# A change to a kernel

A Trainium2 kernel in raw Bass. Each change is traced through the code before it is run; then its result is given, and at the end why.

## The inputs

From the reference program:

~~~python
D_MODEL = 1024
BATCH = 1
SEQ = 512
DEPTH = 2
A_HEADS = 4
A_HEAD_DIM = 64
A_WIDTH = A_HEADS * 2 * A_HEAD_DIM
Q_BLOCK = 128
B_WIDTH = 512
B_GROUPS = 4
B_GROUP_DIM = B_WIDTH // B_GROUPS
B_CHUNK = 128
C_HEADS = 8
C_HEAD_DIM = 64
C_WIDTH = C_HEADS * C_HEAD_DIM
C_PATTERNS = ((128, 1), (512, 4), (2048, 16))
C_BLOCK = 128
N_BRANCH = 3
BRANCH_WIDTH = 512
IN_COLS = 4 * A_WIDTH + 3 * B_WIDTH + 4 * C_WIDTH + N_BRANCH * D_MODEL
ROPE_THETA = 500000.0
ROPE_FRAC = 4
EPS = 1e-6
HEAD_DIM = 64
GROUP_HEADS = 4
GROUP_WIDTH = GROUP_HEADS * HEAD_DIM
N_GROUPS = 4
MIX_WIDTH = N_GROUPS * GROUP_WIDTH
BLOCK = 128
NEG_INF = -1e30
FOX_H = GROUP_HEADS
FOX_BIAS_INIT = 3.0
MLA_H = GROUP_HEADS
MLA_Q_RANK = D_MODEL // 4
MLA_KV_RANK = D_MODEL // 8
MLA_NOPE = HEAD_DIM
MLA_ROPE = HEAD_DIM // 2
MLA_V = HEAD_DIM
ROPE_THETA_2 = 10000.0
SB_H = GROUP_HEADS
SWA_H = GROUP_HEADS
SWA_KV_H = 2
WINDOW = 128
D_FF = ((8 * D_MODEL + 767) // 768) * 256
ALPHA = (2.0 * DEPTH) ** 0.25
def setup_inputs(seed=0):
    out = dict(first_inputs(seed))
    for name, value in second_inputs(seed + 1).items():
        if name != "x":
            out[name + "_2"] = value
    return out
def setup_inputs(seed=0):
    import zlib
    import numpy as np
    out = dict(_drawn_inputs(seed))
    spreads = {}
    factors = {'lam_k1': 2.705,
     'lam_q2': 2.928,
     'subln_g': 3.949,
     'sgu_ln_g': 7.19,
     'sgu_ln_b': 8.0,
     'fox_b_f_2': 64.0,
     'mla_g_q_2': 8.0,
     'mla_g_kv_2': 7.242,
     'swa_sinks_2': 7.216,
     'mix_g_2': 5.257}
    for name, (base, spread) in spreads.items():
        noise = np.random.default_rng([zlib.crc32(name.encode()), seed]).standard_normal(out[name].shape)
        drawn = base * np.exp(spread * noise) if base else spread * noise
        out[name] = __import__('jax').numpy.asarray(drawn.astype(out[name].dtype))
    for name, factor in factors.items():
        out[name] = (out[name] * factor).astype(out[name].dtype)
    return out
~~~

## The kernel

This version passes the check below. Parts that the changes do not touch are left out, as marked.

~~~python
import math
from contextlib import ExitStack
import concourse.bass as bass
from concourse import mybir
F32 = mybir.dt.float32
F32R = mybir.dt.float32r
I32 = mybir.dt.int32
ALU = mybir.AluOpType
ACT = mybir.ActivationFunctionType
AX = mybir.AxisListType
DEPTH = 2
SEQ = 512
D = 1024
P = 128
NB = SEQ // P
KD = D // P
UNIT = 1024
RAW = 4
AHEAD = 2
EPS = 1e-6
LN_EPS = 1e-5
ALPHA = (2.0 * DEPTH) ** 0.25
NEG = -(2.0 ** 100)
HD = 64
B1_V = 0
B1_UZ = 4
B1_HEADS = 12
B1_GATE = 44
GATE_TURN = 4
B1_OUT = 80
B1_UNITS = 88
N_ATT = 8
N_A = 4
B2_PACKED = (("wq0",), ("wk",), ("wv",), ("cq0",), ("cq1",), ("wq1",), ("ckv",), ("kr",), ("uq0", "uqr", "uk0", "uv0"), ("sq0",),
             ("uq1", "uk1", "uv1"), ("gates",), ("sk0",), ("sv0",), ("sq1",), ("sk1",), ("sv1",),
             ("fq0",), ("fk0",), ("fv0",), ("fq1",), ("fk1",), ("fv1",))
GATES_AT = B2_PACKED.index(("gates",))
B2_RING = B2_PACKED[:GATES_AT] + B2_PACKED[GATES_AT + 1:]
B2_TILES = tuple(name for unit in B2_RING for name in unit)
B2_KT = {"uq0": 2, "uq1": 2, "uqr": 2, "uk0": 1, "uk1": 1, "uv0": 1, "uv1": 1}
B2_WO = len(B2_RING)
MIX_TILES = ((len(B2_TILES) + 1) // 2, len(B2_TILES) // 2)
FF_PARTS = (12, 10)
FF_FIRST = (0, FF_PARTS[0])
B2_FFN = B2_WO + 8
B2_PART = (B2_FFN, B2_FFN + 3 * FF_PARTS[0])
B2_UNITS = B2_FFN + 3 * sum(FF_PARTS)
C_IDENT, C_ONES, C_NTRI, C_NONES, C_ROPE1, C_ROPE2, C_UPPER = (P * i for i in range(7))
C_SEL = 7 * P
C_INV = C_SEL + 4 * P
C_KEEP = C_INV + 8
M_CAUSAL, M_STRICT = 0, P
M_MULT = 2 * P
M_WIDTH = M_MULT + SEQ
P1_NORM, P1_SUBLN, P1_LAM, P1_INIT, P1_KEEP = 0, 8, 9, 9 + 4 * HD, 10 + 4 * HD
P1_COLS = 11 + 4 * HD
P2_GQ, P2_GKV, P2_MIX, P2_BF, P2_SINK = 0, 2, 3, 11, 12
P2_GIN, P2_BIN, P2_G1, P2_B1 = 16, 24, 32, 40
P2_COLS = 48
COLS = max(P1_COLS, P2_COLS)
ROWP = 2048
class Steps:
    def __init__(self, eng, sem):
        self.eng, self.sem, self.n = eng, sem, 0
    def __call__(self, ins):
        ins.then_inc(self.sem, 1)
        self.n += 1
        return self.n
    def wait(self, value=None):
        self.eng.wait_ge(self.sem, self.n if value is None else value)
TOTAL1 = {"unit_done": B1_UNITS, "tile_out0": 20 + 3 * KD, "tile_out1": 20 + 3 * KD, "tok_ready": 3 * (NB - 1), "tok_out": 2 * NB,
          "r_ready": 16, "r_out": 16, "rot_loaded0": 64 * N_ATT, "rot_loaded1": 64 * N_ATT, "qk_ready": 2 * N_ATT, "qk_placed": 96 * N_ATT,
          "scores_ready": 64, "max_ready": 64, "probs_ready": 64, "probs_normed": 32, "t_ready": 48, "t_out": 48,
          "pv_done": 32, "o_out": N_ATT, "sq_ready": N_A, "rs_ready": N_A, "z_ready": 4 + N_ATT, "v_ready": NB,
# ... lines 75 to 81 stand in the diff
          "latent_ready": 3, "gu_ready": 22}
class Counts:
    def __init__(self, names, stage):
        self.names, self.ones, self.twos = names, min(stage, DEPTH), max(stage - DEPTH, 0)
    def __call__(self, sem, value):
        name = self.names.get(sem.num, "")
        return self.ones * TOTAL1.get(name, 0) + self.twos * TOTAL2.get(name, 0) + value
def program(nc, x_in, pos_in, const_in, mask_in, swa_in, rope2_in, col_in, w_in, row1_in,
            row2_in, out):
    ctx = ExitStack()
    with ctx:
        base = nc.sbuf_base
        top = [(base + 31) // 32 * 32]
        addr = {}
        def sb(name, shape, dt=F32, at=None):
            size = 4
            for s in shape[1:]:
                size *= s
            offset = top[0] if at is None else at
            addr[name] = offset
            if at is None:
                top[0] += (size + 31) // 32 * 32
            return nc.alloc_sbuf_tensor_at(name, shape, dt, offset=offset)
        names = {}
        def sem(name):
            made = ctx.enter_context(nc.semaphore(name))
            names[made.num] = name
            return made
        x = sb("x", [P, NB, D])
        h_hi = sb("h_hi", [P, KD, SEQ], F32R)
        h_lo = sb("h_lo", [P, KD, SEQ], F32R)
        raw_w = [sb(f"raw_w{s}", [P, UNIT]) for s in range(RAW)]
        w_lo = [sb(f"w_lo{s}", [P, UNIT], F32R, at=addr[f"raw_w{s}"]) for s in range(RAW)]
        w_hi = [sb(f"w_hi{s}", [P, UNIT], F32R) for s in range(RAW)]
        act_hi = sb("act_hi", [P, 12, SEQ], F32R)
        act_lo = sb("act_lo", [P, 12, SEQ], F32R)
        const = sb("const", [P, C_KEEP])
        ident_r = sb("ident_r", [P, P], F32R)
        sbmask = sb("sbmask", [P, P])
        sbmask_r = sb("sbmask_r", [P, P], F32R, at=addr["sbmask"])
        causal = sb("causal", [P, SEQ])
        mult = sb("mult", [P, SEQ])
        swa = sb("swa", [P, 4, 2 * P])
        cos = sb("cos", [P, SEQ])
        sin = sb("sin", [P, SEQ])
        rowp = sb("rowp", [P, ROWP])
        colp = sb("colp", [P, COLS])
        small = sb("small", [P, 64])
        ext = [sb(f"ext{i}", [P, SEQ]) for i in range(4)]
        junk = sb("junk", [P, D], at=addr["ext0"])
        shared = top[0]
        qs = [sb(f"qs{i}", [P, SEQ]) for i in range(2)]
        ks = [sb(f"ks{i}", [P, SEQ]) for i in range(2)]
        vs = [sb(f"vs{i}", [P, NB, P]) for i in range(2)]
        raw_t = [sb(f"raw_t{i}", [P, SEQ]) for i in range(2)]
        prob = [sb(f"prob{i}", [P, SEQ]) for i in range(2)]
        pn = [sb(f"pn{i}", [P, SEQ]) for i in range(2)]
        pT = [sb(f"pT{i}", [P, SEQ]) for i in range(2)]
        sz = [sb(f"sz{i}", [P, SEQ]) for i in range(2)]
        z_t = sb("z_t", [P, SEQ])
        nrm = sb("nrm", [P, SEQ])
        rope_a = sb("rope_a", [P, SEQ])
        rope_b = sb("rope_b", [P, SEQ])
        ytmp = sb("ytmp", [P, SEQ])
        rot_t = [sb(f"rot_t{i}", [P, SEQ], at=addr["swa"] + 4 * SEQ * i) for i in range(2)]
        hn = [sb(f"hn{tb}", [P, D], at=shared + 4 * D * (tb % 2) + 16 * D * (tb // 2)) for tb in range(NB)]
# ... lines 148 to 173 left out
        k_lo = [[sb(f"k_lo{2 * i + m}", [P, SEQ], F32R, at=at) for m, at in enumerate(pair)]
                for i, pair in enumerate(((addr["ks0"], addr["ks1"]), (addr["rope_b"], addr["const"] + 4 * C_SEL)))]
        q_lo = sb("q_lo", [P, SEQ], F32R, at=addr["qs0"])
        sq_tmp = rope_b
        sq_hi = sb("sq_hi", [P, SEQ], F32R, at=addr["rope_b"])
# ... lines 179 to 205 left out
        small_done = sem("small_done")
        unit_done = sem("unit_done")
        tile_out = [sem(f"tile_out{b}") for b in range(2)]
        tok_ready = sem("tok_ready")
        tok_out = sem("tok_out")
# ... lines 211 to 223 left out
        r_ready = sem("r_ready")
        r_out = sem("r_out")
        rot_loaded = [sem(f"rot_loaded{i}") for i in range(2)]
        rot_cleared = sem("rot_cleared")
        qk_ready = sem("qk_ready")
# ... lines 229 to 256 left out
        gate_in = sem("gate_in")
        key_placed = sem("key_placed")
# ... lines 259 to 301 left out
        def block_of(h, half, tb):
            return h[:, 4 * half:4 * half + 4, tb * P:(tb + 1) * P]
        def by_k(bank):
            return bank[:, :].rearrange("p (k t) -> p k t", t=P)
        def normed(e, tb, half):
            return (NB + 1) * e + tb + 1 + (half if tb == NB - 1 else 0) - 1 if e else tb + 1
        def place(e, tb, half):
            return 2 * NB * e + (2 * tb + half if e else NB * half + tb) + 1
        def entry_transpose(pe, e, tb, src, halves=(0, 1)):
# ... lines 311 to 316 left out
            for half in halves:
                if half and e and tb == NB - 1:
                    pe.wait_ge(norm_in, normed(e, tb, 1))
                for k in range(4):
                    last = nc.tensor.transpose(entry_banks(e, tb)[half][:, k * P:(k + 1) * P],
                                               src[:, (4 * half + k) * P:(4 * half + k + 1) * P], ident)
                last.then_inc(xt_ready, 1)
        def entry_hi(act, e, tb, halves=(0, 1)):
            for half in halves:
                act.wait_ge(xt_ready, place(e, tb, half))
                nc.scalar.activation(block_of(h_hi, half, tb), by_k(entry_banks(e, tb)[half]), ACT.Copy).then_inc(xt_hi, 1)
        def entry_lo(dve, e, tb, halves=(0, 1)):
            for half in halves:
                dve.wait_ge(xt_hi, place(e, tb, half))
                nc.vector.tensor_tensor(block_of(h_lo, half, tb), by_k(entry_banks(e, tb)[half]),
                                        block_of(h_hi, half, tb).bitcast(F32), ALU.subtract).then_inc(xt_lo, 1)
# ... lines 333 to 363 left out
        def tile_part(pe, n, b, before, ks, kt=KD, mov=None, at=0, done=unit_done):
# ... lines 365 to 404 left out
        def tok_unit(pe, n0, j, units, kts, st_hi, st_lo, before, banks=TOK):
            split_wait(pe, n0 + j)
            for tb in range(NB):
                if j == 0 and before:
                    pe.wait_ge(tok_out, before - NB + tb + 1)
                last = tok_block(n0 + j, j, tb, kts, st_hi, st_lo, banks)
                if j == units - 1 and tb < NB - 1:
                    last.then_inc(tok_ready, 1)
# ... lines 413 to 417 left out
        def tok_group_by_block(pe, n0, units, kts, st_hi, st_lo, before, operand, after, banks=TOK):
# ... lines 419 to 423 left out
        def tok_rest_by_block(pe, n0, units, kts, st_hi, st_lo, after, banks=TOK):
            for tb in range(NB):
# ... lines 426 to 431 left out
                if tb < NB - 1:
                    last.then_inc(tok_ready, 1)
                after(tb)
        def tok_wait(dve, before, tb, n_end):
            if tb < NB - 1:
                dve.wait_ge(tok_ready, before + tb + 1)
# ... lines 438 to 483 left out
        def masked_max(bank, mask, to, low):
            return nc.vector.tensor_tensor_reduce(out=to, in0=bank, in1=mask, scale=-1.0, scalar=3.0e38,
# ... lines 486 to 501 left out
        for step in range(STEPS):
            for half in range(2):
                PARTS[step, half], queue = queue[:QUOTA[step][half]], queue[QUOTA[step][half]:]
                ENDS[step, half] = [name for name, k in PARTS[step, half] if k == B2_KT.get(name, KD) - 1]
# ... lines 506 to 509 left out
        for n, unit in enumerate(B2_RING):
            at = 0
            for name in unit:
                WHERE[name] = (n, at)
                at += B2_KT.get(name, KD)
                before = sum(signal is small_done for signal, _ in DONE.values())
                DONE[name] = (unit_done, n + 1) if name == unit[-1] else (small_done, before + 1)
# ... lines 517 to 520 left out
        ROTATE2 = {5: "kr", 6: "qr"}
        GATE_STEP = 13
        rot2 = {"kr": rope_b, "qr": nrm}
# ... lines 524 to 526 left out
        assert len(R1) == TOTAL1["r_out"] and len(R2) == TOTAL2["r_out"]
        assert sum(signal is small_done for signal, _ in DONE.values()) == TOTAL2["small_done"]
# ... lines 529 to 539 left out
        def v_name(a):
            return "wv" if KIND[a] == SWA else f"{PREFIX[KIND[a]]}v{a % 2}"
        def v_of(a):
            return vw_t if KIND[a] == SWA else vs[a % 2]
        def head_of(a, m):
            i = a % 2
            return i + 2 * m if KIND[a] == SWA else 2 * i + m
        def first_key(a, qb):
            return max(0, qb - 1) * P if KIND[a] == SWA else 0
        def u_of(a, qb, m):
            return 8 * SOFTMAX[a] + 2 * qb + m
        def w_of(a, j):
            return 8 * (a - SB0) + 2 * j
        def banks(a, qb):
            if KIND[a] == SB:
                return (S, T)[qb % 2]
            return PT if a == N_ATT - 1 and qb % 2 == 0 else S
        def probs_at(a, qb):
            return sz if KIND[a] == FOX and qb % 2 else prob
        def sb_weights_at(j):
            return pT if j % 2 else (z_t, qr_t)
        def softplus_at(j):
            return pn if j % 2 else (rope_a, ext[3])
        def sums_of(a, j):
            return 6 * (a - SB0) + 2 * j
        WO_BANKS = ((*PT, S[0], R), (*T, O, S[1]))
        TAIL = STEPS - NB - 1
        assert not any(PARTS[step, half] for step in range(TAIL, STEPS) for half in range(2))
        OUT_FILL = {TAIL + 2: 0, TAIL + 3: 1}
        OUT_AT = (ext[0], ext[1], ext[0], ext[1], ext[0], ext[1], ext[3], rope_a)
        def step_before(a, qb, steps=1):
            return divmod(NB * a + qb - steps, NB) if NB * a + qb >= steps else None
        def is_sb(step):
            return step >= 0 and KIND[step // NB] == SB
        mla_scale = (HD + HD // 2) ** -0.5
        def sync_program(sp):
            def load(n):
                r = TURN[n]
                if r >= RAW:
                    sp.wait_ge(unit_done, RING[r - RAW] + 1)
                if n in KR_UNITS:
                    raw = raw_w[r % RAW][:, :].rearrange("p (k c) -> p k c", c=P)
                    gates = stored_at(n) - KR_AT + GATES_AT
                    for unit, cols in ((stored_at(n), slice(32, P)), (gates, slice(0, 32))):
                        sp.dma_start(raw[:, :, cols], w_in[unit, :, :].rearrange("p (k c) -> p k c", c=P)[:, :, cols]) \
                          .then_inc(raw_loaded[r % RAW], 16)
                    return
                sp.dma_start(raw_w[r % RAW][:, :], w_in[stored_at(n), :, :]).then_inc(raw_loaded[r % RAW], 16)
            def load_extra(e, freed):
                sp.wait_ge(unit_done, freed)
                for i in range(2):
                    n = FIRST_OF[e] + i
                    sp.dma_start(raw_of(n), w_in[stored_at(n), :, :]).then_inc(extra_loaded[i], 16)
            sp.dma_start(const[:, 0:2 * P], const_in[:, 0:2 * P]).then_inc(ident_loaded, 16)
            sp.dma_start(colp[:, :], col_in[0, :, :]).then_inc(cols_loaded, 16)
            for tb in range(NB):
                sp.dma_start(x[:, tb, :], x_in[tb * P:(tb + 1) * P, :]).then_inc(x_loaded[tb], 16)
                if tb < 2:
                    load(tb)
            load(2)
            load(3)
            sp.dma_start(cos[:, :].bitcast(I32), pos_in.partition_broadcast(P)).then_inc(pos_loaded, 16)
            sp.dma_start(const[:, C_INV:C_KEEP], const_in[:, C_INV:C_KEEP]).then_inc(inv_loaded, 16)
            sp.dma_start(const[:, 2 * P:C_SEL], const_in[:, 2 * P:C_SEL]).then_inc(params_loaded, 16)
            sp.dma_start(rowp[:, :], row1_in[0, :, :]).then_inc(rows_loaded, 16)
            sp.dma_start(causal[:, SEQ - P:SEQ], mask_in[:, M_CAUSAL:M_CAUSAL + P]).then_inc(masks_loaded, 16)
# ... lines 606 to 614 stand in the diff
                    for which, tile in enumerate("qk"):
                        if head_unit(tile, f) == n:
                            sp.wait_ge(tile_out[n % 2], at(tile_out[n % 2], before1(n) + 1))
                            exchange(rot_t[which], raw_t[which], which, HD, 8)
            def place1(at, n):
                for f in range(N_ATT):
                    for which, tile in enumerate("qk"):
                        if head_unit(tile, f) == n:
                            sp.wait_ge(qk_ready, at(qk_ready, 2 * f + which + 1))
                            for m in range(2):
                                own, other = slice(HD * m, HD * m + HD), slice(HD * (1 - m), HD * (2 - m))
                                dst = (k_two if which else q_two)[f % 2][m]
                                src = dst if which else q_lo
                                sp.dma_start(dst[other, :].bitcast(F32), src[own, :].bitcast(F32)).then_inc(qk_placed, 16)
                                if which:
                                    lo = k_lo[f % 2][m]
                                    sp.dma_start(lo[other, :].bitcast(F32), lo[own, :].bitcast(F32)).then_inc(qk_placed, 16)
            def exchange2(at, n):
                for which, (name, tile) in enumerate((("kr", "kr"), ("qr", "uqr"))):
                    if WHERE[tile][0] == n:
                        t = TILE[tile]
                        sp.wait_ge(tile_out[t % 2], at(tile_out[t % 2], t // 2 + 1))
                        exchange(rot2[name], raw_t[which], which, 32, 16, 0 if which else 32)
                        if which:
                            sp.wait_ge(qk_ready, at(qk_ready, 1))
                            sp.dma_start(z_t[0:32, :], z_t[32:64, :]).then_inc(key_placed, 16)
            for stage in range(2 * DEPTH):
                layer, n0 = stage % DEPTH, first_unit(stage)
                at = Counts(names, stage)
                for n in range(n0 if stage else RAW, first_unit(stage + 1)):
                    if n not in EXTRA:
                        load(n)
                    if stage < DEPTH:
                        if n == n0 + B1_OUT + 3:
                            load_extra(ENTRY1[1] if stage == 0 else ENTRY2[0], n0 + B1_OUT)
                        if n == n0 + B1_HEADS + RAW:
                            sp.wait_ge(rot_cleared, stage + 1)
                        exchange1(at, n - RAW - n0)
                        place1(at, n - RAW - 1 - n0)
                        if n == n0 + PARAMS1:
                            sp.dma_start(colp[:, :], col_in[stage + 1, :, :]).then_inc(cols_loaded, 16)
                            if stage + 1 < DEPTH:
                                sp.dma_start(rowp[:, :], row1_in[stage + 1, :, :]).then_inc(rows_loaded, 16)
                            else:
                                sp.dma_start(const[:, C_SEL:C_INV], const_in[:, C_SEL:C_INV]).then_inc(sel_loaded, 16)
                                sp.dma_start(swa[:, :, :], swa_in.rearrange("p (h c) -> p h c", h=4)).then_inc(swa_loaded, 16)
                                sp.dma_start(gain_row[:, :], row2_in[0, 0, :, 0:D]).then_inc(final_loaded, 16)
                                sp.dma_start(cos[:, :], rope2_in[0, :, :]).then_inc(rope2_loaded, 16)
                                sp.dma_start(sin[:, :], rope2_in[1, :, :]).then_inc(rope2_loaded, 16)
                        continue
                    exchange2(at, n - RAW - n0)
                    if n == n0 + B2_FFN:
                        sp.dma_start(ln_row[:, :], row2_in[layer, 1, :, :]).then_inc(ln_rows_loaded, 16)
                    elif n == n0 + B2_FFN + 2 and stage + 1 < 2 * DEPTH:
                        sp.dma_start(colp[:, :], col_in[stage + 1, :, :]).then_inc(cols_loaded, 16)
                    elif n == n0 + B2_WO + 4:
                        load_extra(ENTRY_FF[layer], n0 + B2_WO + 2)
                    elif n == first_unit(stage + 1) - 4 and stage + 1 < 2 * DEPTH:
                        load_extra(ENTRY2[layer + 1], n0 + B2_PART[1])
                    elif n == n0 + B2_FFN + 6:
                        sp.dma_start(ln_row[:, :], row2_in[layer, 2, :, :]).then_inc(ln_rows_loaded, 16)
            for tb in range(NB - 1):
                sp.wait_ge(final_ready, tb + 1)
                sp.dma_start(out[tb * P:(tb + 1) * P, :], x[:, tb, :]).then_inc(stored, 16)
            sp.wait_ge(final_ready, NB)
            sp.dma_start(out[(NB - 1) * P:NB * P, 0:SEQ], x[:, NB - 1, 0:SEQ]).then_inc(stored, 16)
# ... lines 681 to 711 left out
        def tensor_block1(pe, layer):
            at, n0, e = Counts(names, layer), layer * B1_UNITS, ENTRY1[layer]
            def v_block(j, tb):
# ... lines 715 to 720 left out
                elif j == NB - 1:
                    last.then_inc(tok_ready, 1)
# ... lines 723 to 763 left out
            def mix(g):
                pe.wait_ge(vb_ready, at(vb_ready, 2 * NB))
                if g:
                    pe.wait_ge(r_out, at(r_out, g))
# ... lines 768 to 770 left out
                last.then_inc(r_ready, 1)
            def tile1(n, half):
                tile_part(pe, n0 + n, n % 2, at(tile_out[n % 2], before1(n)), range(4 * half, 4 * half + 4))
            for g in range(4):
                for j in range(2):
                    for half in range(2):
                        tile1(B1_UZ + 2 * g + j, half)
                if g:
                    mix(g - 1)
            def v_transpose(f):
                n = head_unit("v", f)
                pe.wait_ge(tile_out[n % 2], at(tile_out[n % 2], before1(n) + 1))
                pe.wait_ge(r_out, at(r_out, R1["v", f]))
                for b in range(NB):
                    last = nc.tensor.transpose(R[:, b * P:(b + 1) * P], raw_t[0][:, b * P:(b + 1) * P], ident)
                last.then_inc(r_ready, 1)
            def sum_squares(a):
                pe.wait_ge(sq_ready, at(sq_ready, a + 1))
                pe.wait_ge(r_out, at(r_out, R1["sum", a]))
                nc.tensor.matmul(R[:, :], ones_r[:, :], act_hi[:, 9, :], start=True, stop=False)
                nc.tensor.matmul(R[:, :], ones_r[:, :], sq_lo[:, :], start=False, stop=True).then_inc(r_ready, 1)
# ... lines 792 to 815 left out
            def pv(a, qb):
                if qb == 0:
                    pe.wait_ge(r_out, at(r_out, R1["v", a] + 1))
# ... lines 819 to 829 left out
            def fill(a, qb, half):
                if fill_of(a, qb):
                    tile1(head_unit(*fill_of(a, qb)), half)
# ... lines 833 to 849 left out
            def gate_early(step):
                if step in GATE_EARLY:
                    if 0 in GATE_EARLY[step]:
                        pe.wait_ge(r_out, at(r_out, R1["v", LAST] + 1))
# ... lines 854 to 911 left out
            tok_group_by_block(pe, n0 + B1_OUT + 4, 4, KD, mrg_hi, mrg_lo, at(tok_out, NB), (merged, at(merged, 0)), after)
        def scalar_block1(act, st, layer):
# ... lines 914 to 936 left out
            else:
                cast_to(act, n0 + 1)
                for tb in range(NB):
                    act.wait_ge(tok_out, at(tok_out, tb - NB + 1))
# ... lines 941 to 953 left out
            for tb in range(NB):
                if tb < NB - 1:
                    act.wait_ge(tok_ready, at(tok_ready, tb + 1))
# ... lines 957 to 991 left out
            def raw_copy(tile, f):
                n = head_unit(tile, f)
                act.wait_ge(unit_done, n0 + n + 1)
                if tile == "q" and f:
                    act.wait_ge(r_ready, at(r_ready, R1["v", f - 1] + 1))
                elif tile == "k" and f:
                    act.wait_ge(qk_ready, at(qk_ready, 2 * f))
                elif tile == "v":
                    act.wait_ge(qk_ready, at(qk_ready, 2 * f + 1))
                nc.scalar.activation(raw_t[tile == "k"][:, :], PT[n % 2][:, :], ACT.Copy,
                                     scale=HD ** -0.5 if tile == "q" else 1.0).then_inc(tile_out[n % 2], 1)
            def v_copy(f):
                act.wait_ge(r_ready, at(r_ready, R1["v", f] + 1))
                if f >= 2:
                    act.wait_ge(pv_done, at(pv_done, 4 * (f - 1)))
                nc.scalar.activation(vs[f % 2][:, :, :], R[:, :].rearrange("p (b c) -> p b c", c=P), ACT.Copy) \
                  .then_inc(r_out, 1)
# ... lines 1009 to 1021 left out
            def output_rstd(a):
                act.wait_ge(r_ready, at(r_ready, R1["sum", a] + 1))
                nc.scalar.activation(nrm[:, :], R[:, :], ACT.Ln, scale=1.0 / P, bias=EPS).then_inc(r_out, 1)
                act.wait_ge(r_out, at(r_out, R1["sum", a] + 1))
# ... lines 1026 to 1096 left out
        def first_entry(dve, e, n, lam_dots):
# ... lines 1098 to 1101 left out
            def norm_half(tb, half):
                rms_scale(dve, e, tb, slice(SEQ * half, SEQ * (half + 1)), norm_in if half else first_half)
# ... lines 1104 to 1127 left out
        def vector_block1(dve, st, layer):
            at, n0, e = Counts(names, layer), layer * B1_UNITS, ENTRY1[layer]
            def residual(tb, c=1):
                if layer:
                    tok_wait(dve, at(tok_ready, (NB - 1) * (c - 2)), tb, n0)
                    cols = slice(c * SEQ, (c + 1) * SEQ)
                    nc.vector.tensor_tensor(x[:, tb, cols], x[:, tb, cols], TOK[tb][:, :], ALU.add).then_inc(tok_out, 1)
# ... lines 1135 to 1211 left out
            for g in range(4):
# ... lines 1213 to 1220 left out
                dve.wait_ge(r_ready, at(r_ready, g + 1))
                bias = rowp[:, 2 * SEQ + g * P:2 * SEQ + (g + 1) * P].unsqueeze(1).to_broadcast([P, NB, P])
                nc.vector.tensor_tensor(rope_a[:, :].rearrange("p (c t) -> p c t", c=NB),
                                        R[:, :].rearrange("p (c t) -> p c t", c=NB), bias, ALU.add).then_inc(r_out, 1)
                dve.wait_ge(r_out, at(r_out, g + 1))
# ... lines 1226 to 1234 left out
            def rotate(tile, f):
                which = "qk".index(tile)
                dve.wait_ge(rot_loaded[which], at(rot_loaded[which], 64 * (f + 1)))
                two = (k_two if which else q_two)[f % 2]
                if which or f:
                    dve.wait_ge(qk_ready, at(qk_ready, 2 * f + which))
# ... lines 1241 to 1248 left out
                if which:
# ... lines 1250 to 1255 left out
                    last.then_inc(qk_ready, 1)
                else:
                    nc.vector.tensor_tensor(q_lo[:, :], rope_a[:, :], two[0][:, :].bitcast(F32), ALU.subtract) \
                      .then_inc(qk_ready, 1)
# ... lines 1260 to 1358 left out
            for tb in range(NB):
                tok_wait(dve, at(tok_ready, NB - 1), tb, n0 + B1_OUT + 4)
                nc.vector.tensor_tensor(x[:, tb, 0:SEQ], x[:, tb, 0:SEQ], TOK[tb][:, :], ALU.add).then_inc(tok_out, 1)
        def tensor_block2(pe, layer):
# ... lines 1363 to 1374 left out
            def r_free(name):
                if R2[name]:
                    pe.wait_ge(r_out, at(r_out, R2[name]))
            def v_transpose(name):
# ... lines 1379 to 1382 left out
                last.then_inc(r_ready, 1)
            def sum_squares(name, squares):
# ... lines 1385 to 1392 left out
                last.then_inc(r_ready, 1)
            def operands_wait(a):
# ... lines 1395 to 1398 left out
                elif KIND[a] == MLA:
                    pe.wait_ge(qk_ready, at(qk_ready, 2))
                    pe.wait_ge(key_placed, at(key_placed, 16))
# ... lines 1402 to 1420 left out
            def scores(a, qb):
# ... lines 1422 to 1433 left out
                for m in range(2):
# ... lines 1435 to 1438 left out
                    elif kind == MLA:
                        r0 = HD * m + 32 * (a % 2)
                        r = slice(r0, r0 + 32)
                        nc.tensor.matmul(S[m][:, 0:nk], qr_t[r, block_q], z_t[r, 0:nk], start=False, stop=True,
                                         tile_position=(r0, 0)).then_inc(scores_ready, 1)
# ... lines 1444 to 1451 left out
            def v_wait(a):
                pe.wait_ge(r_out, at(r_out, R2[v_name(a)] + 1))
# ... lines 1454 to 1509 left out
            def fill(step, half):
                for name in dict.fromkeys(name for name, k in PARTS[step, half]):
                    part(name, [k for other, k in PARTS[step, half] if other == name])
# ... lines 1513 to 1526 left out
            for step in range(STEPS):
# ... lines 1528 to 1534 left out
                if step in OUT_FILL:
# ... lines 1536 to 1538 left out
                    pe.wait_ge(r_out, at(r_out, R2["fv1"] + 1))
# ... lines 1540 to 1567 left out
            for tb in range(NB):
                if tb == NB - 1:
                    pe.wait_ge(r_out, at(r_out, R2["e7"] + 1))
# ... lines 1571 to 1574 left out
            for tb in range(NB):
                last = tok_block(n0 + B2_WO + 4, 3, tb, KD, act_hi, act_lo, WO_BANKS[0])
                last.then_inc(tok_ready if tb < NB - 1 else unit_done, 1)
# ... lines 1578 to 1584 left out
            for hf in range(2):
# ... lines 1586 to 1593 left out
                for c in range(2):
# ... lines 1595 to 1597 left out
                    if hf and c:
                        tok_group_by_block(pe, at_unit, *args, at(tok_out, NB * g), operand, after_ff)
                    else:
                        tok_group(pe, at_unit, *args, at(tok_out, NB * g), operand)
        def scalar_block2(act, st, layer):
# ... lines 1603 to 1605 left out
            for tb in range(NB):
                if layer == 0:
                    act.wait_ge(tok_out, at(tok_out, tb - NB + 1))
# ... lines 1609 to 1623 left out
            def tile_copy(name):
                t = TILE[name]
                done_wait(name)
                if name == "uv0":
                    act.wait_ge(qk_ready, at(qk_ready, 1))
                elif name == "uv1":
                    act.wait_ge(qk_ready, at(qk_ready, 2))
# ... lines 1631 to 1635 left out
            def v_copy(name):
                act.wait_ge(r_ready, at(r_ready, R2[name] + 1))
# ... lines 1638 to 1641 left out
                nc.scalar.activation(dst, R[:, :].rearrange("p (b c) -> p b c", c=P), ACT.Copy).then_inc(r_out, 1)
            def rstd(name, dst, width):
                act.wait_ge(r_ready, at(r_ready, R2[name] + 1))
                nc.scalar.activation(dst[:, :], (S[1] if name == "e7" else R)[:, :], ACT.Ln, scale=1.0 / width, bias=EPS).then_inc(r_out, 1)
                act.wait_ge(r_out, at(r_out, R2[name] + 1))
# ... lines 1647 to 1702 left out
            def gate_log():
                act.wait_ge(gate_in, at(gate_in, 1))
# ... lines 1705 to 1760 left out
                ln_stat(act, st, LN1[layer], tb)
                if tb < 2:
                    entry_hi(act, ff, tb)
            entry_hi(act, ff, 2)
            entry_hi(act, ff, 3)
            for hf in range(2):
                units, tiles = n0 + B2_PART[hf], FF_PARTS[hf]
                done = [tiles_before + FF_FIRST[hf] for tiles_before in MIX_TILES]
                cast_to(act, units + 3)
                for j in range(tiles):
                    act.wait_ge(unit_done, units + 2 * j + 1)
                    act.wait_ge(tile_out[1], at(tile_out[1], done[1] + j))
                    nc.scalar.activation(nrm[:, :], PT[0][:, :], ACT.Silu).then_inc(tile_out[0], 1)
                    cast_to(act, units + 2 * j + 4)
        def ln_entry(dve, st, e, i, n, residual):
            split_to(dve, n)
            dve.wait_ge(ln_rows_loaded, 16 * (i + 1))
            for tb in range(NB):
                residual(tb)
                gained = ln_gain(st, i, tb)
                if tb == NB - 1:
                    st.wait(gained)
                    for c in range(2):
                        ln_scale(dve, i, tb, slice(SEQ * c, SEQ * (c + 1))).then_inc(norm_in, 1)
                    split_to(dve, n + 1)
                    entry_lo(dve, e, tb - 1)
                    continue
                if tb:
                    entry_lo(dve, e, tb - 1, (0,))
                st.wait(gained)
                ln_scale(dve, i, tb).then_inc(norm_in, 1)
                if tb:
                    entry_lo(dve, e, tb - 1, (1,))
            entry_lo(dve, e, 3)
            split_to(dve, n + 3)
        def residual_sum(dve, before, n_end, c, scale, tb, sums, banks=TOK):
            cols = slice(c * SEQ, (c + 1) * SEQ)
            tok_wait(dve, before, tb, n_end)
            acc = dict(accum_out=small[:, 2 * tb + c:2 * tb + c + 1]) if sums else {}
            nc.vector.scalar_tensor_tensor(out=x[:, tb, cols], in0=x[:, tb, cols], scalar=scale,
                                           in1=banks[tb][:, :], op0=ALU.mult, op1=ALU.add, **acc).then_inc(tok_out, 1)
        def centre(dve, done, tb):
            dve.wait_ge(tok_out, done)
            nc.vector.tensor_scalar(small[:, 52 + tb:53 + tb], small[:, 2 * tb:2 * tb + 1],
                                    small[:, 2 * tb + 1:2 * tb + 2], -1.0 / D, ALU.add, ALU.mult).then_inc(ln_centre, 1)
        def last_down(dve, layer):
            at, n_end, g = Counts(names, DEPTH + layer), first_unit(DEPTH + layer + 1), 5
            def one(tb):
                residual_sum(dve, at(tok_ready, (NB - 1) * g), n_end, 1, 1.0, tb, True)
                centre(dve, at(tok_out, NB * g + tb + 1), tb)
                dve.wait_ge(ln_centre, NB * LN2[layer] + tb + 1)
            return one
        def vector_block2(dve, st, layer):
            at, n0, e, ff = Counts(names, DEPTH + layer), first_unit(DEPTH + layer), ENTRY2[layer], ENTRY_FF[layer]
            def last_out(tb):
                tok_wait(dve, at(tok_ready, -(NB - 1)), tb, n0)
                nc.vector.tensor_tensor(x[:, tb, SEQ:D], x[:, tb, SEQ:D], TOK[tb][:, :], ALU.add).then_inc(tok_out, 1)
            if layer == 0:
                dve.wait_ge(final_loaded, 16)
                rms_entry(dve, e, n0, last_out)
            else:
                ln_entry(dve, st, e, LN2[layer - 1], n0, last_down(dve, layer - 1))
            dve.wait_ge(cols_loaded, 16 * (DEPTH + layer + 1))
            if layer == 0:
                dve.wait_ge(sel_loaded, 16)
                st(nc.vector.tensor_copy(sel_r[:, :], const[:, C_SEL:C_SEL + 4 * P]))
                dve.wait_ge(rope2_loaded, 32)
                st.wait(st(nc.vector.tensor_reduce(rot_sign, rope2, AX.X, ALU.add)))
                st(nc.vector.tensor_scalar(sin[:, :], sin[:, :], rot_sign, -1.0, ALU.mult, ALU.mult))
            for h in range(4):
                st(nc.vector.tensor_scalar(small[:, 48 + h:49 + h], colp[:, P2_SINK + h:P2_SINK + h + 1], -1.0, None, ALU.mult))
            st.wait()
            def row_max(a, qb, m):
                u, c = u_of(a, qb, m), 2 * qb + m
                nm = small[:, 24 + c:25 + c]
                nk = (qb + 1) * P - first_key(a, qb)
                dve.wait_ge(scores_ready, at(scores_ready, u + 1))
                if u >= 2:
                    dve.wait_ge(probs_normed, at(probs_normed, u // 2 - (KIND[a] == FOX and not is_sb(NB * a + qb - 1))))
                if (a, qb) == (SB0 + 2, 0):
                    dve.wait_ge(sb_sp, at(sb_sp, TOTAL2["sb_sp"]))
                elif (a, qb) == (SB0 + 2, 1):
                    dve.wait_ge(sb_cum, at(sb_cum, TOTAL2["sb_cum"]))
                mask = swa[:, head_of(a, m), 2 * P - nk:2 * P] if KIND[a] == SWA else causal[:, SEQ - nk:SEQ]
                top_ = masked_max(banks(a, qb)[m][:, 0:nk], mask, probs_at(a, qb)[m][:, 0:nk], nm)
                if KIND[a] != SWA:
                    top_.then_inc(max_ready, 1)
                    return
                st.wait(st(top_))
                h = head_of(a, m)
                nc.vector.tensor_tensor(nm, nm, small[:, 48 + h:49 + h], ALU.min).then_inc(max_ready, 1)
            def normalise(a, qb):
                u, nk = u_of(a, qb, 0), (qb + 1) * P - first_key(a, qb)
                l, r = small[:, 32 + 2 * qb:34 + 2 * qb], small[:, 40:42]
                dve.wait_ge(probs_ready, at(probs_ready, u + 2))
                if NB * a + qb > TAIL:
                    dve.wait_ge(probs_normed, at(probs_normed, u // 2))
                if KIND[a] == SWA:
                    st.wait(st(nc.vector.tensor_tensor(l, l, small[:, 44:46], ALU.add)))
                st.wait(st(nc.vector.reciprocal(r, l)))
                if u:
                    dve.wait_ge(t_ready, at(t_ready, u))
                if (a, qb) == (SB0 + 2, 0):
                    dve.wait_ge(sb_cum, at(sb_cum, TOTAL2["sb_cum"]))
                st.wait(st(nc.vector.tensor_scalar(pn[0][:, 0:nk], probs_at(a, qb)[0][:, 0:nk], small[:, 40:41], None, ALU.mult)))
# ... lines 1866 to 1872 stand in the diff
                nc.vector.tensor_tensor(dst[:, :], rope_a[:, :], rot[:, :], ALU.add).then_inc(qk_ready, 1)
            def scaled_split(src, gain, rs, i, ready, count):
                st.wait(st(nc.vector.scalar_tensor_tensor(out=ytmp[:, :], in0=src[:, :], scalar=gain, in1=rs[:, :],
                                                          op0=ALU.mult, op1=ALU.mult)))
                st.wait(st(nc.vector.tensor_copy(act_hi[:, i, :], ytmp[:, :])))
                nc.vector.tensor_tensor(act_lo[:, i, :], ytmp[:, :], act_hi[:, i, :].bitcast(F32), ALU.subtract) \
                  .then_inc(ready, 1)
                dve.wait_ge(ready, at(ready, count))
            def query_latents(i):
                scaled_split(cq_t[i], colp[:, P2_GQ + i:P2_GQ + i + 1], sz[0], 8 + i, latent_ready, 1 + i)
            def group_norm(t):
                if t % 2 == 0:
                    dve.wait_ge(rs_ready, at(rs_ready, SQUARES[f"e{t + 1}"]))
                scaled_split(OUT_AT[t], colp[:, P2_MIX + t:P2_MIX + t + 1], nrm, t, y_ready, t + 1)
            def gate_logits():
                t = TILE["kr"]
                dve.wait_ge(tile_out[t % 2], at(tile_out[t % 2], t // 2 + 1))
                nc.vector.tensor_scalar(sz[0][0:4, :], raw_t[0][0:4, :], colp[0:4, P2_BF:P2_BF + 1], -1.0,
                                        ALU.add, ALU.mult).then_inc(gate_in, 1)
            def gate_sums():
                dve.wait_ge(gate_ln, at(gate_ln, 1))
                y = sz[0][0:4, :]
                st.wait(st(nc.vector.scalar_tensor_tensor(out=y, in0=y, scalar=0.0, in1=sz[1][0:4, :],
                                                          op0=ALU.max, op1=ALU.add)))
                cum = sz[1][0:4, :]
                st.wait(st(nc.vector.tensor_tensor_scan(cum, y, y, 0.0, ALU.add, ALU.bypass)))
                st.wait(st(nc.vector.tensor_scalar(cum_r[:, :], const[:, C_NTRI:C_NTRI + SEQ], 0.0, None, ALU.mult)))
                st.wait(st(nc.vector.tensor_copy(cum_r[0:4, :], cum)))
                nc.vector.tensor_tensor(cum_r[32:36, :], cum, cum_r[0:4, :].bitcast(F32), ALU.subtract) \
                  .then_inc(gate_ready, 1)
            def sb_softplus_sum(a, j):
                lo, w = (NB - 1 - j) * P, w_of(a, j)
                if w >= 4:
                    dve.wait_ge(sb_cum, at(sb_cum, w - 2))
                elif w == 2:
                    dve.wait_ge(t_ready, at(t_ready, u_of(SB0 - 1, NB - 1, 1) + 1))
                for m in range(2):
                    dve.wait_ge(sb_ln, at(sb_ln, w + m + 1))
                    nc.vector.scalar_tensor_tensor(out=softplus_at(j)[m][:, lo:SEQ], in0=banks(a, j)[m][:, lo:SEQ], scalar=0.0,
                                                   in1=prob[m][:, lo:SEQ], op0=ALU.max, op1=ALU.add).then_inc(sb_sp, 1)
            def sb_clear():
                for m in range(2):
                    st(nc.vector.memset(sz[m][:, :], 0.0))
                st.wait()
            def sb_add(a, j):
                lo, w = (NB - 1 - j) * P, w_of(a, j)
                for m in range(2):
                    dve.wait_ge(sb_sp, at(sb_sp, w + m + 1))
                    dve.wait_ge(sb_cum, at(sb_cum, w + m + 1))
                    nc.vector.tensor_tensor(sz[m][:, lo:SEQ], sz[m][:, lo:SEQ], softplus_at(j)[m][:, lo:SEQ], ALU.add) \
                      .then_inc(sb_sum, 1)
                dve.wait_ge(sb_sum, at(sb_sum, sums_of(a, j) + 2))
            def add_squares(name, a, b):
                dve.wait_ge(sq_parts, at(sq_parts, TWO_SQUARES[name]))
                nc.vector.tensor_tensor(a[:, :], a[:, :], b[:, :], ALU.add).then_inc(sq_ready, 1)
            def add_and_split(name):
                dve.wait_ge(sq_parts, at(sq_parts, TWO_SQUARES[name]))
                st.wait(st(nc.vector.tensor_tensor(nrm[:, :], nrm[:, :], sq_tmp[:, :], ALU.add)))
                st.wait(st(nc.vector.tensor_copy(sq_hi[:, :], nrm[:, :])))
                nc.vector.tensor_tensor(sq_lo[:, :], nrm[:, :], sq_hi[:, :].bitcast(F32), ALU.subtract).then_inc(sq_ready, 1)
            def next_split(name):
                if DONE[name][0] is unit_done:
                    split_to(dve, n0 + WHERE[name][0] + 3)
            for name in FIRST:
                next_split(name)
            for step in range(STEPS):
# ... lines 1939 to 1969 left out
                elif ROTATE2.get(step - 1) == "qr":
                    rotate("qr", 1, qr_t)
# ... lines 1972 to 1998 left out
            def last_mix(tb):
                residual_sum(dve, at(tok_ready, NB - 1), n0 + B2_WO + 8, 1, ALPHA, tb, True, WO_BANKS[1])
                centre(dve, at(tok_out, NB + tb + 1), tb)
                dve.wait_ge(ln_centre, NB * LN1[layer] + tb + 1)
            for tb in range(NB):
                residual_sum(dve, at(tok_ready, 0), n0 + B2_WO + 5, 0, ALPHA, tb, True, WO_BANKS[0])
            ln_entry(dve, st, ff, LN1[layer], n0 + B2_FFN, last_mix)
            for hf in range(2):
# ... lines 2007 to 2019 left out
                for c in range(2 - hf):
                    g, end = 2 + 2 * hf + c, units + 2 * tiles + tiles // 2 * (c + 1)
                    split_to(dve, end + 1)
                    for tb in range(NB):
                        dve.wait_ge(tok_out, at(tok_out, NB * g))
                        residual_sum(dve, at(tok_ready, (NB - 1) * g), end, c, 1.0 if hf else ALPHA, tb, hf == 1)
# ... lines 2026 to 2132 left out
def _constants(np):
# ... lines 2134 to 2140 left out
    for at, width, half in ((C_ROPE1, HD, HD // 8), (C_ROPE2, 32, 16)):
        for p in range(P):
            d = p % width
            if d < half:
                c[p + half, at + p] = -1
            elif d < 2 * half:
                c[p - half, at + p] = 1
# ... lines 2148 to 2214 left out
~~~

## The check

Each version is built for the chip and then run in the instruction-level simulator with its race detector on. The run must end, and the outputs must be finite and agree with the reference within bounds. A version can fail by a data race, a semaphore race, a deadlock, NaN or inf, wrong values, a read of memory that it has not written, or a refusal by the build. The simulator fills memory that was never written with NaN and refuses most reads of bytes that still belong to an earlier tile.

## Change 1, to the kernel above

~~~diff
--- before.py
+++ after.py
@@ -75,7 +75,7 @@
           "vb_ready": 2 * NB, "y_ready": 12, "merged": KD, "stat_ready": 1, "lam_exp": 2,
           "sq_parts": N_A}
 TOTAL2 = {"unit_done": B2_UNITS, "tile_out0": MIX_TILES[0] + 22, "tile_out1": MIX_TILES[1] + 22,
-          "tok_ready": 6 * (NB - 1), "tok_out": 6 * NB, "small_done": 5, "r_ready": 13, "r_out": 13, "rot_loaded0": 128, "rot_loaded1": 128, "gate_in": 1, "key_placed": 16, "qk_ready": 2,
+          "tok_ready": 6 * (NB - 1), "tok_out": 6 * NB, "small_done": 5, "r_ready": 13, "r_out": 13, "rot_loaded0": 96, "rot_loaded1": 128, "gate_in": 1, "key_placed": 16, "qk_ready": 2,
           "scores_ready": 48, "max_ready": 48, "probs_ready": 48, "probs_normed": 24, "t_ready": 48, "t_out": 48,
           "pv_done": 32, "o_out": 8, "sq_ready": 6, "sq_parts": 5, "rs_ready": 6, "y_ready": 8, "sb_scores": 16,
           "sb_ln": 16, "sb_sp": 16, "sb_cum": 16, "sb_sum": 12, "sb_prob": 16, "gate_ln": 1, "gate_ready": 1,
@@ -606,9 +606,8 @@
             sp.dma_start(mult[:, :], mask_in[:, M_MULT:M_MULT + SEQ]).then_inc(masks_loaded, 16)
             sp.dma_start(sbmask[:, :], mask_in[:, M_STRICT:M_STRICT + P]).then_inc(masks_loaded, 16)
             def exchange(dst, src, which, width, half, first=0):
-                for r in range(0, P, width):
-                    r0 = max(r, first)
-                    for to, of in ((r, r0 + half), (r + half, r0)):
+                for r in range(first, P, width):
+                    for to, of in ((r, r + half), (r + half, r)):
                         sp.dma_start(dst[to:to + half, :], src[of:of + half, :]).then_inc(rot_loaded[which], 16)
             def exchange1(at, n):
                 for f in range(N_ATT):
@@ -1866,7 +1865,7 @@
                 nc.vector.tensor_scalar(pn[1][:, 0:nk], probs_at(a, qb)[1][:, 0:nk], small[:, 41:42], None, ALU.mult) \
                   .then_inc(probs_normed, 1)
             def rotate(name, buf, dst):
-                dve.wait_ge(rot_loaded[buf], at(rot_loaded[buf], 128))
+                dve.wait_ge(rot_loaded[buf], at(rot_loaded[buf], 128 if name == "qr" else 96))
                 rot = rot2[name]
                 st(nc.vector.tensor_tensor(rope_a[:, :], raw_t[buf][:, :], cos[:, :], ALU.mult))
                 st.wait(st(nc.vector.tensor_tensor(rot[:, :], rot[:, :], sin[:, :], ALU.mult)))
~~~

### Trace

1. The hunks, in order.
 - `TOTAL2["rot_loaded0"]` goes from 128 to 96, a term in `Counts` for later stages.
 - `exchange` loses `r0 = max(r, first)`. It now starts at `first` and swaps only within its own group. It writes `rot_t[which]`, `rope_b` or `nrm` and increments `rot_loaded[which]`.
 - The block 2 `rotate` waits for 128 if `name == "qr"`, else 96, on `rot_loaded[buf]`.

2. DMAs per call.
 - `exchange1` passes `HD, 8` with `first=0`, so r = 0, 64. The pairs are (0 from 8), (8 from 0), (64 from 72), (72 from 64), as before, because max(r, 0) = r. That is 4 × 16 = 64, matching `64 * (f + 1)`.
 - "qr" passes first 0, width 32, half 16. r = 0, 32, 64, 96 gives 8 DMAs, or 128, unchanged.
 - "kr" passes first 32. r = 32, 64, 96 gives 6 DMAs, or 96. The old r = 0 trip, (0 from 48) and (16 from 32), is gone.

3. Do the semaphore values agree in every stage?
 - `TOTAL1` gives `rot_loaded0` 64·8 = 512 per block 1 layer.
 - Stage 2 has ones = 2, twos = 0: the wait is 1024 + 96 = 1120, and the increments total 1024 + 96.
 - Stage 3 has twos = 1: 1024 + 96 + 96 = 1216, again the full count.
 - Each wait needs every increment issued so far. The Trainium skill says only the full 16 per DMA means its data has landed, and nothing smaller is accepted here. `rot_loaded1` keeps 128 in both total and wait.

4. Which buffer does each name use? `enumerate((("kr", "kr"), ("qr", "uqr")))` makes "kr" index 0 and "qr" index 1. `rotate("qr", 1, qr_t)` is printed; the "kr" call lies in left-out lines. Its buffer must be 0, since the exchange reads `raw_t[0]` and `gate_logits` takes tile "kr" from `raw_t[0]`. The 96 falls on the semaphore with six DMAs.

5. What now stands in `rope_b[0:32]`? `rotate` still runs `rot[:, :] * sin[:, :]` over all 128 partitions, so rows 0:32 are read without a fresh load. Are they unwritten, hence NaN? `k_lo[1][0]` is placed at `addr["rope_b"]`. For odd f in block 1, `place1` copies `lo[own, :]` with own = 0:64 to the other half. Those rows are therefore real finite data before any block 2 stage. In block 2, `sq_tmp`, `sq_hi` and `rotate` itself also write this buffer. Stale but finite numbers times `sin` stay finite.

6. Does the stale product reach a result? `dst = rope_a + rot` puts it in `z_t[0:32]`. Rows 0:32 of the "kr" unit come from the gates unit (`slice(0, 32)`), so `rope_a` already put gate logits times cos there; the old value was no key either. After `sp.wait_ge(qk_ready, at(qk_ready, 1))`, SP issues `z_t[0:32, :]` from `z_t[32:64, :]`, replacing all 32 rows. Rows 32:64 use `raw_t` rows 32:64 and rot rows loaded from (32 from 48), (48 from 32), exactly as before.

7. Could a score read the stale rows first? For a even and m = 0, r0 = 0, so `z_t[0:32]` is a matmul operand. `operands_wait` holds MLA on `key_placed` at 16, incremented by that copy. Other groups start at 32, 64 and 96, which the six DMAs fill.

8. Was the removed DMA also an ordering link for rows 0:32? Vector now overwrites them without a load in between. It still waits for six DMAs issued on SP after the same `tile_out` wait as the two removed ones. Whatever made those removed writes safe against earlier users precedes that wait, so it precedes Vector's access by the same chain. The k_lo write to rows 0:64 spans row 32, so rows 0:32 have no separate printed writer.

9. Other users of `raw_t[0]`: fewer reads of rows 32:64 leave fewer hazards. The remaining reads are still fully counted by the 96 before `qk_ready` releases later copies such as "uv0". No operand or shape is new, and no space is added.

10. Weighing. No fault was found. The riskiest access is Vector's read of unloaded `rope_b[0:32]`; its contents are written and finite, and the copy into `z_t[0:32, :]` under `key_placed` replaces its product before use. Counts match in both layers. The forecast is a pass; the remaining doubt lies in left-out users of `rope_b`.

Verdict before the run: it passes the check (chance of passing: 92 in 100).

### Result

The version read memory that it had not written, or went out of bounds.

~~~text
RuntimeError: Attempt to read data for sbuf tensor rope_b_102 (id: 59) accessed memory that's potentially conflicting with
  - k_lo2_144 (line 104, 
~~~

## Trying a fix

The message refuses a read through `rope_b_102` (id 59) because its bytes conflict with `k_lo2_144`; the text is cut after "line 104,". `k_lo2` is `k_lo[1][0]`, placed at `addr["rope_b"]`. With `range(first, P, width)` and first 32, the "kr" exchange no longer writes `rope_b[0:32]`, so after block 1 these rows still belong to `k_lo2`. `rotate` then reads all 128 rows in `rot[:, :] * sin[:, :]`. Finite contents do not help: this read needs bytes last written through its own tensor. A repair must write `rope_b[0:32]` before that read. A memset on Vector after `rot_loaded` does so without the two dropped DMAs and avoids operands starting at partition 32. The "qr" and block 1 exchanges still fill all they filled before.

~~~diff
--- before.py
+++ after.py
@@ -1868,4 +1868,6 @@
                 dve.wait_ge(rot_loaded[buf], at(rot_loaded[buf], 128 if name == "qr" else 96))
                 rot = rot2[name]
+                if name == "kr":
+                    st.wait(st(nc.vector.memset(rot[0:32, :], 0.0)))
                 st(nc.vector.tensor_tensor(rope_a[:, :], raw_t[buf][:, :], cos[:, :], ALU.mult))
                 st.wait(st(nc.vector.tensor_tensor(rot[:, :], rot[:, :], sin[:, :], ALU.mult)))
~~~

The memset makes rows 0:32 belong to `rope_b` again in both layers, and `st.wait` orders it before the multiply. It comes after the six counted DMAs, which follow the same `tile_out` wait as the removed writes, so earlier users stay ordered. `z_t[0:32]` is still replaced under `key_placed`. DMA counts stay at 96, and `st` counts its own step. The remaining risk is a left-out user of `rope_b` or of the step semaphore; a pass is likely. Chance of passing: 88 in 100.

The patched version passed the check.

The run confirms that a write to `rope_b[0:32]` before `rotate` reads those rows ends the refusal; nothing was run on a chip. The try's "must write" is too strong: a multiply and an add that both leave rows 0:32 of `rot` out would not read them either, and that was not tried. It only quiets the check: the product in rows 0:32 is still replaced under `key_placed`. The dropped DMAs stay dropped. In exchange, Vector's first multiply now waits for the memset. That rows 0:32 were last written through `k_lo2` rests on left-out lines, which the try did not say.

## Why change 1 failed

The check's text gives the rule: most reads of bytes that still belong to an earlier tile are refused, and this one was, whatever the bytes hold and wherever the result goes. Before the change, the DMAs (0 from 48) and (16 from 32) rewrote those rows under `rope_b`. By the printed code a chip would read stale finite numbers and discard them, so only the checker objects; not run on a chip.

The trace in hindsight. Step 5 went wrong. It found the deciding fact, `k_lo[1][0]` at `addr["rope_b"]`, but asked only "unwritten, hence NaN?" and closed with "Stale but finite numbers times `sin` stay finite". The check states a second refusal, that of bytes belonging to an earlier tile, and step 5 did not test it.

Step 5 also said that `sq_tmp`, `sq_hi` and `rotate` write the buffer, without placing any such write to rows 0:32 before this read; `rotate`'s own write comes after its read of the same rows. The "k_lo write to rows 0:64" of step 8 lies in left-out lines: for `k_lo2`, `place1` reads rows 0:64 and writes rows 64:128.

Steps 2, 3, 6 and 7 hold on recount: six DMAs, 96, 1120, 1216, and the copy held by `key_placed`. The patched version keeps those counts and passes. Step 10 repeated step 5's error.

To carry over. When a change drops a write to part of a buffer that shares its address with another name, check under which name each row was last written before every later read that covers it; finite contents and a discarded result do not satisfy this checker.
